# A change to a kernel

A Trainium2 kernel in raw Bass. Each change is traced through the code before it is run; then its result is given, and at the end why.

## The inputs

From the reference program:

~~~python
D_MODEL = 1024
BATCH = 1
SEQ = 256
DEPTH = 1
CONV_WIDTH = 512
CONV_KERNEL = 3
N_HEADS = 8
HEAD_DIM = 64
ATTN_WIDTH = N_HEADS * HEAD_DIM
MOBA_BLOCK = 256
MOBA_TOPK = 3
QUERY_CHUNK = 32
N_GROUPS = 4
EXPERTS_PER_GROUP = 8
N_EXPERTS = N_GROUPS * EXPERTS_PER_GROUP
EXPERT_TOPK = 2
D_EXPERT = 256
LN_EPS = 1e-5
IN_COLS = 3 * CONV_WIDTH + 3 * ATTN_WIDTH + 2 * D_MODEL
SPLITS = [CONV_WIDTH, 2 * CONV_WIDTH, 3 * CONV_WIDTH,
          3 * CONV_WIDTH + ATTN_WIDTH, 3 * CONV_WIDTH + 2 * ATTN_WIDTH,
          3 * CONV_WIDTH + 3 * ATTN_WIDTH, 3 * CONV_WIDTH + 3 * ATTN_WIDTH + D_MODEL]
kernel_name = 'hybrid_conv_moba_hmoe'
_drawn_inputs = setup_inputs
def setup_inputs(seed: int = 0) -> dict:
    key = jax.random.key(seed)
    ks = jax.random.split(key, 16)
    beta = (8.0 * DEPTH) ** -0.25
    nrm = lambda k, shape, sc: jax.random.normal(k, shape, jnp.float32) * sc
    ones = lambda n: jnp.ones((n,), jnp.float32)
    col_scale = jnp.concatenate([
        ones(CONV_WIDTH), ones(CONV_WIDTH), beta * ones(CONV_WIDTH),
        ones(ATTN_WIDTH), ones(ATTN_WIDTH), beta * ones(ATTN_WIDTH), ones(2 * D_MODEL)])
    return {
        'x': nrm(ks[0], (BATCH, SEQ, D_MODEL), 1.0),
        'w_in': nrm(ks[1], (DEPTH, D_MODEL, IN_COLS), D_MODEL ** -0.5) * col_scale,
        'conv_w': nrm(ks[2], (DEPTH, CONV_KERNEL, CONV_WIDTH), CONV_KERNEL ** -0.5),
        'w_out_conv': nrm(ks[3], (DEPTH, CONV_WIDTH, D_MODEL), beta * CONV_WIDTH ** -0.5),
        'w_out_attn': nrm(ks[4], (DEPTH, ATTN_WIDTH, D_MODEL), beta * ATTN_WIDTH ** -0.5),
        'w_o': nrm(ks[5], (DEPTH, D_MODEL, D_MODEL), beta * D_MODEL ** -0.5),
        'ln1_g': 1.0 + nrm(ks[6], (DEPTH, D_MODEL), 0.02),
        'ln1_b': nrm(ks[7], (DEPTH, D_MODEL), 0.02),
        'w_router_group': nrm(ks[8], (DEPTH, D_MODEL, N_GROUPS), D_MODEL ** -0.5),
        'w_router_expert': nrm(ks[9], (DEPTH, D_MODEL, N_EXPERTS), D_MODEL ** -0.5),
        'w_gate': nrm(ks[10], (DEPTH, N_EXPERTS, D_MODEL, D_EXPERT), beta * D_MODEL ** -0.5),
        'w_up': nrm(ks[11], (DEPTH, N_EXPERTS, D_MODEL, D_EXPERT), beta * D_MODEL ** -0.5),
        'w_down': nrm(ks[12], (DEPTH, N_EXPERTS, D_EXPERT, D_MODEL), beta * D_EXPERT ** -0.5),
        'ln2_g': 1.0 + nrm(ks[13], (DEPTH, D_MODEL), 0.02),
        'ln2_b': nrm(ks[14], (DEPTH, D_MODEL), 0.02),
    }
def setup_inputs(seed=0):
    import zlib
    import numpy as np
    out = dict(_drawn_inputs(seed))
    spreads = {}
    factors = {'ln1_b': 2.755, 'ln2_g': 7.51, 'ln2_b': 7.873, 'ln1_g': 2.675}
    for name, (base, spread) in spreads.items():
        noise = np.random.default_rng([zlib.crc32(name.encode()), seed]).standard_normal(out[name].shape)
        drawn = base * np.exp(spread * noise) if base else spread * noise
        out[name] = __import__('jax').numpy.asarray(drawn.astype(out[name].dtype))
    for name, factor in factors.items():
        out[name] = (out[name] * factor).astype(out[name].dtype)
    return out
~~~

## The kernel

This version passes the check below. Parts that the changes do not touch are left out, as marked.

~~~python
import numpy as np
import concourse.bass as bass
from concourse import mybir
from contextlib import ExitStack
F32 = mybir.dt.float32
F32R = mybir.dt.float32r
BF16 = mybir.dt.bfloat16
I32 = mybir.dt.int32
ALU = mybir.AluOpType
ACT = mybir.ActivationFunctionType
AX = mybir.AxisListType
P = 128
SEQ, DM = 256, 1024
TT = SEQ // P
KC = DM // P
CW, AW = 512, 512
CC = CW // P
NH, HD = 8, 64
NG, EPG, DE = 4, 8, 256
NE = NG * EPG
FC = DE // P
QE = 4
NQ = NE // QE
SLOTS = P // QE
NL = NG + NE
EPS = 1e-5
ALPHA = 2.0 ** 0.25
SCALE = HD ** -0.5
MASKED = -1e30
MAX_ROUNDS = NQ + TT * SEQ // SLOTS
N_CONSTS = 11
N_SMALL = 16 * 7
FAR = 1000000
COL_B, COL_C, COL_X, COL_Q, COL_K, COL_V = (CW * i for i in range(6))
COL_GA = 3 * CW + 3 * AW
COL_GB = COL_GA + DM
GRP = 2 * P
NRAW, NSPL = 2, 4
HALF = 512
X1_PARTS = TT
Y_PIECES = ((4, 0, HALF), (5, HALF, HALF + HALF // 2), (6, HALF + HALF // 2, DM))
NY = len(Y_PIECES)
WARM_X, WARM_UNIT, WARM_NORM = 4, 4, 4
WARM_ROUND = 4, 3
WARM_LAST = 2, 4, 6
WARM_ROUTE = 9
KHALF = KC // 2
KPARTS = ((0, 1), (1, 2), (2, KHALF), (KHALF, 6), (6, KC))
XG_BANK = 4, 7, 5, 4, 7
GATE_PARTS = ((0, 2), (2, KHALF), (KHALF, KC))
NK = len(KPARTS)
def hybrid_block(nc, x, w_in, conv_w, w_out_conv, w_out_attn, w_o, ln1_g, ln1_b,
# ... lines 53 to 68 left out
    with ctx:
        def sb(name, shape, dt=F32, where=ctx):
            return where.enter_context(nc.sbuf_tensor(name, shape, dt))
        def sem(name):
            return ctx.enter_context(nc.semaphore(name))
# ... lines 74 to 89 left out
        ident = sb("ident", [P, P])
# ... lines 91 to 125 left out
        x1T = sb("x1T", [P, KC, SEQ], where=x1T_scope)
        x1T_scope.close()
        mix_scope = ExitStack()
        xh = sb("xh", [P, KC, SEQ], F32R, mix_scope)
        xl = sb("xl", [P, KC, SEQ], F32R, mix_scope)
# ... lines 131 to 133 left out
        wl = sb("wl", [P, NSPL, KC * P], F32R, mix_scope)
        mix_scope.close()
        gu1 = sb("gu1", [P, QE, 2, KC, DE])
        z_scope = ExitStack()
        zh = sb("zh", [P, CC, SEQ], F32R, z_scope)
        zl = sb("zl", [P, CC, SEQ], F32R, z_scope)
        z_scope.close()
        dn_z_scope = ExitStack()
        dn_z = sb("dn_z", [P, FC, DM], where=dn_z_scope)
        dn_z_scope.close()
        lng = sb("lng", [P, DM])
        lnb = sb("lnb", [P, DM])
        o_scope = ExitStack()
        oh = sb("oh", [P, CC, SEQ], F32R, o_scope)
        ol = sb("ol", [P, CC, SEQ], F32R, o_scope)
        o_scope.close()
        dn_o_scope = ExitStack()
        dn_o = sb("dn_o", [P, FC, DM], where=dn_o_scope)
        dn_o_scope.close()
        ln_row = sb("ln_row", [P, 2, DM])
        y_scope = ExitStack()
        yh = sb("yh", [P, 2, SEQ], F32R, y_scope)
        yl = sb("yl", [P, 2, SEQ], F32R, y_scope)
        y_scope.close()
        lT_scope = ExitStack()
        lT = sb("lT", [P, TT, P], where=lT_scope)
        lT_scope.close()
        xg_scope = ExitStack()
        xg = sb("xg", [P, KC, P], where=xg_scope)
        xg_scope.close()
        tab_scope = ExitStack()
        sb("tab_gap", [P, KHALF * P], where=tab_scope)
        rounds_f = sb("rounds_f", [P, 4, 16], where=tab_scope)
        passed = sb("passed", [P, MAX_ROUNDS + 1, NQ], where=tab_scope)
        chosen = sb("chosen", [P, TT, NE], BF16, tab_scope)
        quad_f = sb("quad_f", [P, MAX_ROUNDS + 1], where=tab_scope)
        rounds_i = sb("rounds_i", [P, 1, 16], I32, tab_scope)
        tab_scope.close()
        h_scope = ExitStack()
        hs = sb("hs", [P, DE], where=h_scope)
        sb("h_gap", [P, DM - DE - FC * P], where=h_scope)
        hT = sb("hT", [P, FC, P], where=h_scope)
        h_scope.close()
        ys = sb("ys", [P, DM])
        comb_scope = ExitStack()
        hot = sb("hot", [P, TT, 2, NE], BF16, comb_scope)
        part = sb("part", [P, TT, NE], where=comb_scope)
        share = sb("share", [P, 2, TT, NG + 1], where=comb_scope)
        comb_scope.close()
        sg_scope = ExitStack()
        sg = sb("sg", [P, DE], where=sg_scope)
        sg_scope.close()
        yt1_scope = ExitStack()
        yt1 = sb("yt1", [P, SEQ], where=yt1_scope)
        yt1_scope.close()
        put = sb("put", [P, SEQ])
        raw1_scope = ExitStack()
        raw1 = sb("raw1", [P, KC * GRP], where=raw1_scope)
        raw1_scope.close()
        x1p = sb("x1p", [P, TT, KC, P])
        sig_scope = ExitStack()
        sig = sb("sig", [P, 2, 2 * SEQ], where=sig_scope)
        sig_scope.close()
        offs_scope = ExitStack()
        offs = sb("offs", [P, TT, NL], where=offs_scope)
        sb("offs_gap", [P, DM - TT * NL], where=offs_scope)
        route_scope = ExitStack()
        wr_scope = ExitStack()
        wr = sb("wr", [P, KC, 2 * NL], where=wr_scope)
        rsum_b = sb("rsum_b", [P, 2 * NL], where=wr_scope)
        wr_scope.close()
        rt_scope = ExitStack()
        rt = sb("rt", [P, 4, TT, NL], where=rt_scope)
        top = sb("top", [P, TT, 8], where=rt_scope)
        top_id = sb("top_id", [P, TT, 8], mybir.dt.uint32, rt_scope)
        sb("rt_gap", [P, 336], where=rt_scope)
        before = sb("before", [P, P], BF16, route_scope)
        ones_b = sb("ones_b", [P, P], BF16, route_scope)
        zeros_b = sb("zeros_b", [P, P], BF16, route_scope)
        expert_id = sb("expert_id", [P, NE], mybir.dt.uint32, route_scope)
        group_key = sb("group_key", [P, NG], where=route_scope)
        neg_mean = sb("neg_mean", [P, TT], where=route_scope)
        both = sb("both", [P, NL], where=route_scope)
        sb("route_gap", [P, 88], where=route_scope)
        round_id = sb("round_id", [P, MAX_ROUNDS + 1], where=route_scope)
        route_scope.close()
        rt_scope.close()
        offs_scope.close()
        dn_r = sb("dn_r", [P, FC, DM])
        bank = [ctx.enter_context(nc.psum_tensor(f"bank{i}", [P, HALF], F32)) for i in range(8)]
        gu = [gu0, gu1]
        raw = [raw0, raw1]
        yt = [yt0, yt1]
        dn_early = [dn_z, dn_o, dn_x, dn_r]
        NE_EARLY = len(dn_early)
        result = gu0[:, 0, 0, :, :].rearrange("p k c -> p (k c)").rearrange("p (t d) -> p t d", t=TT)
# ... lines 230 to 282 left out
        nmax_done = sem("nmax_done")
        moment_done = sem("moment_done")
        rstd_done = sem("rstd_done")
        z_sb = [sem(f"z_sb{t}") for t in range(TT)]
        neg_mean_done = sem("neg_mean_done")
        x1p_done = sem("x1p_done")
        acc_done = sem("acc_done")
        wrb_done = sem("wrb_done")
        bias_ps = sem("bias_ps")
        bias_read = sem("bias_read")
        x1_done = sem("x1_done")
        x1T_ps = sem("x1T_ps")
        parts_ps = sem("parts_ps")
        lT_done = sem("lT_done")
        logit_ps = sem("logit_ps")
        gexp_in = sem("gexp_in")
        gexp_done = sem("gexp_done")
        routed = sem("routed")
        chosen_done = sem("chosen_done")
        offs_read = sem("offs_read")
        rank_ps = sem("rank_ps")
        rank_read = sem("rank_read")
        rounds_done = sem("rounds_done")
        quads_done = sem("quads_done")
        y_link = sem("y_link")
        rstd2_done = sem("rstd2_done")
# ... lines 309 to 332 left out
        lead = [("ga", 0), ("gb", 0), ("ca", 0)]
        NA = len(phase_a)
        PB = NA + len(lead)
        JP = KC // 2
        START = {"q": COL_Q, "k": COL_K, "v": COL_V, "cc": COL_C, "cx": COL_X, "cb": COL_B,
                 "ga": COL_GA, "gb": COL_GB}
        sequence = (phase_a + lead
                    + [x for j in range(JP - 1) for x in (("ga", j + 1), ("gb", j + 1), ("ca", j + 1), ("wo", j))]
                    + [("wo", JP - 1)])
        UNITS = 2 * len(sequence)
        U0 = 2 * PB
        UPJ = 8
        APART_AT = P // 2
        AHEAD = NSPL - 2
        UA = 12
        LAST_PROBS = UA + 3 * CC
        assert UPJ % NSPL == 0 and UNITS == U0 + UPJ * (JP - 1) + 2
        def unit(n):
            return sequence[n // 2][0], 2 * sequence[n // 2][1] + n % 2
        def evacuated(n):
            mine = ("q", "k", "v", "cc")
            on_act = unit(n)[0] in mine
            return on_act, sum((unit(m)[0] in mine) == on_act for m in range(n + 1))
        block = ctx.enter_context(nc.Block())
        @block.sync
        def _(sp):
# ... lines 359 to 374 left out
            def load_gu(h, q, experts=range(QE), parts=range(2)):
                for c in parts:
                    for e in experts:
                        sp.dma_start(gu[h][:, e, c, :, :],
                                     (wg_v, wu_v)[c][:, bass.ds(q * QE + e, 1), :, :]).then_inc(gu_in[h], 16)
            def load_dn_early(i, rows=slice(0, FC)):
                sp.dma_start(dn_early[i][:, rows, :], wd_v[:, QE + i, rows, :]).then_inc(dn_early_in, 16)
            def load_dn_one(q, e):
                sp.dma_start(dn[:, bass.ds(e, 1), :, :],
                             wd_v[:, bass.ds(q * QE + e, 1), :, :]).then_inc(dn_in[q % 2], 16)
            def load_dn(q):
                for e in range(QE):
                    load_dn_one(q, e)
            def load_dn_cols(i, q):
                _, lo, hi = Y_PIECES[i]
                if i == 0:
                    for j in range(FC):
                        sp.dma_start(dn[:, :, j, lo:hi],
                                     wd_v[:, q * QE:(q + 1) * QE, j, lo:hi]).then_inc(dn_left_in[j], 16)
                    sp.dma_start(dn[:, :, 0, hi:DM],
                                 wd_v[:, q * QE:(q + 1) * QE, 0, hi:DM]).then_inc(dn_first_rows_in, 16)
                else:
                    sp.dma_start(dn[:, :, 1, lo:hi],
                                 wd_v[:, q * QE:(q + 1) * QE, 1, lo:hi]).then_inc(dn_cols_in[i], 16)
            def load_last_gu(c):
                for e in range(QE):
                    for i in range(2 if c and e == QE - 1 else 1):
                        ks = slice(i * KHALF, (i + 1) * KHALF) if c and e == QE - 1 else slice(0, KC)
                        sp.dma_start(gu[(NQ - 1) % 2][:, e, c, ks, :],
                                     (wg_v, wu_v)[c][:, (NQ - 1) * QE + e, ks, :]
                                     ).then_inc(last_up_end if i else last_gu_in[c][e], 16)
# ... lines 406 to 433 left out
            load_pair(n % NRAW, *sequence[n])
            sp.wait_ge(unit_done, UNITS - 6)
            load_gu(1, 1, [0], parts=[1])
            sp.wait_ge(lo_done, UNITS - 2)
            load_gu(1, 1, [1], parts=[0])
            sp.wait_ge(unit_done, UNITS - 4)
            load_dn_early(0)
            load_dn_early(1)
            sp.wait_ge(unit_done, UNITS - 2)
            load_gu(1, 1, [2, 3], parts=[0])
            sp.wait_ge(acc_done, 2 * TT)
            load_gu(1, 1, [3], parts=[1])
            sp.wait_ge(parts_ps, TT)
            load_gu(1, 1, [2], parts=[1])
            sp.wait_ge(offs_read, TT)
            load_dn_early(3, slice(0, 1))
            sp.wait_ge(x1p_done, TT)
            load_gu(1, 1, [0], parts=[0])
            sp.wait_ge(rank_ps, 1)
            sp.wait_ge(gexp_in, 1)
            load_dn_early(3, slice(1, FC))
            def through(q):
                return sp.value_load(bounds[0:1, bass.ds(q, 1)], min_val=1, max_val=MAX_ROUNDS)
            sp.wait_ge(rounds_done, 1)
            over = through(1)
# ... lines 459 to 493 left out
        def _(pool):
            linked = [0]
            def link(ins):
                linked[0] += 1
                ins.then_inc(pool_link, 1)
                pool.wait_ge(pool_link, linked[0])
            def const(ins):
                ins.then_inc(consts, 1)
            link(pool.memset(ident[:, :], 0.0))
            pool.affine_select(out=ident[:, :], in_=ident[:, :], compare_op=ALU.not_equal, fill=1.0,
# ... lines 504 to 526 left out
            for dst, src in ((convw[:, :, 0], convw_v[:, :, 0]), (convw[:, :, 1], convw_v[:, :, 1]),
                             (convw[:, :, 2], convw_v[:, :, 2]), (gcol[:, :], gcol_v), (bcol[:, :], bcol_v),
                             (wrg[:, :, :], wrg_v), (wre[:, :, :], wre_v)):
                pool.dma_start(dst, src, allow_slow_non_contiguous=True).then_inc(small_in, 16)
            pool.wait_ge(consts, N_CONSTS)
            for t in range(TT):
# ... lines 533 to 543 left out
            for t in range(TT):
                into = x1n[:, t, :].rearrange("q (p k) -> q k p", k=KC)
                link(pool.tensor_tensor(into, x1p[:, t, :, :], by_chunk[0], ALU.mult))
                pool.tensor_tensor(into, into, by_chunk[1], ALU.add).then_inc(x1_done, 1)
            pool.wait_ge(x1_done, X1_PARTS)
            for i, v in enumerate((ln2_g, ln2_b)):
# ... lines 550 to 558 left out
        def _(act):
            def high(n, j=None):
                pair, s, more = n // 2, n % NSPL, 0 if j is None else j
                if n % 2 == 0:
                    act.wait_ge(raw_in[pair % NRAW], more * 16 * UPJ // NRAW
                                + 32 * (pair // NRAW + (pair % NRAW > 0)))
                if n >= NSPL:
                    by_pair = n % 2 == 0 and unit(n - NSPL)[0] == "v"
                    act.wait_ge(unit_done, more * UPJ + n - NSPL + 1 + by_pair)
                act.activation(wh[:, s, :].rearrange("p (k c) -> p k c", k=KC),
                               raw[pair % NRAW][:, :].rearrange("p (k c) -> p k c", k=KC)
                               [:, :, n % 2 * P:(n % 2 + 1) * P], ACT.Copy).then_inc(hi_done, 1)
# ... lines 571 to 592 left out
            def x_high(b):
                t, g = b // 2, b % 2
                act.wait_ge(xT_ps, b + 1)
                act.activation(xh[:, g * KHALF:(g + 1) * KHALF, t * P:(t + 1) * P],
                               bank[b][:, :].rearrange("p (k s) -> p k s", k=KHALF),
                               ACT.Copy).then_inc(xh_done, 1)
            def gates(done, halves=range(2)):
                for m in halves:
                    act.wait_ge(unit_done, done + m + 1)
                    act.activation(sig[:, m, :], bank[4 + m][:, :], ACT.Sigmoid).then_inc(sig_done, 1)
            for b in range(2 * TT):
                x_high(b)
            for n in range(2):
                for h in range(2):
                    act.wait_ge(first_in[h], 16)
                    ks = slice(h * KC // 2, (h + 1) * KC // 2)
                    ins = act.activation(wh[:, n, :].rearrange("p (k c) -> p k c", k=KC)[:, ks, :],
                                         raw0[:, :].rearrange("p (k c) -> p k c", k=KC)
                                         [:, ks, n * P:(n + 1) * P], ACT.Copy)
                    ins.then_inc(hi_done if h else first_hi, 1)
            for n in range(U0):
                kind, c = unit(n)
# ... lines 615 to 644 left out
            def y_high(j, m):
                act.wait_ge(y_done, 2 * j + m + 1)
                act.wait_ge(unit_done, UPJ * j + U0 + m - 1)
                act.activation(yh[:, m, :], yt[m][:, :], ACT.Copy).then_inc(yh_done, 1)
# ... lines 649 to 673 left out
            def take_gathered(n):
                for i in range(3):
                    act.wait_ge(xg_ps, NK * n - (NK - 1) + i)
                    lo = KPARTS[i][0]
                    for k in range(*KPARTS[i]):
                        act.activation(xg[:, k, :], bank[XG_BANK[i]][:, (k - lo) * P:(k - lo + 1) * P], ACT.Identity,
                                       scale=gcol[:, k:k + 1], bias=bcol[:, k:k + 1]).then_inc(xg_a, 1)
# ... lines 681 to 703 left out
            for t in range(TT):
                act.wait_ge(rstd2_done, t + 1)
                act.activation(by_rstd[:, t, :], ident[:, :], ACT.Copy, scale=rstd[:, t:t + 1]).then_inc(diag_done, 1)
                if t == 0:
                    act.wait_ge(diag_done, 1)
# ... lines 709 to 716 left out
        def _(dve):
            linked = [0]
            def link(ins):
                linked[0] += 1
                ins.then_inc(dve_link, 1)
                dve.wait_ge(dve_link, linked[0])
            def low(n, j=None):
                pair, s, more = n // 2, n % NSPL, 0 if j is None else j
                dve.wait_ge(hi_done, more * UPJ + n + 1)
                dve.tensor_tensor(wl[:, s, :].rearrange("p (k c) -> p k c", k=KC),
                                  raw[pair % NRAW][:, :].rearrange("p (k c) -> p k c", k=KC)
                                  [:, :, n % 2 * P:(n % 2 + 1) * P],
                                  wh[:, s, :].bitcast(F32).rearrange("p (k c) -> p k c", k=KC),
                                  ALU.subtract).then_inc(lo_done, 1)
            def attention(i):
                c = i // 3
                if i % 3 == 0 and c < CC:
                    for j in range(2):
# ... lines 735 to 737 left out
                        dve.scalar_tensor_tensor(
                            sc[:, j, :, :], dist[:, :, :], float(2.0 ** (-8.0 * (2 * c + j + 1) / NH)),
                            bank[j][:, 0:3 * P].rearrange("p (b k) -> p b k", b=3),
                            ALU.mult, ALU.add).then_inc(score_sb, 1)
                    for j in range(2):
                        dve.wait_ge(score_sb, 2 * c + j + 1)
                        dve.tensor_reduce(nmax[:, j, 0:1], sc[:, j, 0, :], AX.X, ALU.max, negate=True)
                        dve.tensor_reduce(nmax[:, j, 1:2], sc[:, j, 1:3, :], AX.XY, ALU.max,
                                          negate=True).then_inc(nmax_done, 1)
                if i % 3 == 1 and c < CC:
                    dve.wait_ge(exp_done, 2 * c + 2)
# ... lines 749 to 758 left out
            def x_low(b):
                t, g = b // 2, b % 2
                ks, cols = slice(g * KHALF, (g + 1) * KHALF), slice(t * P, (t + 1) * P)
                dve.wait_ge(xh_done, b + 1)
                dve.tensor_tensor(xl[:, ks, cols], bank[b][:, :].rearrange("p (k s) -> p k s", k=KHALF),
                                  xh[:, ks, cols].bitcast(F32), ALU.subtract).then_inc(xl_done, 1)
            for b in range(2 * TT):
                x_low(b)
            for n in range(2):
                for h in range(2):
                    dve.wait_ge(hi_done if h else first_hi, n + 1)
                    ks = slice(h * KC // 2, (h + 1) * KC // 2)
                    ins = dve.tensor_tensor(wl[:, n, :].rearrange("p (k c) -> p k c", k=KC)[:, ks, :],
                                            raw0[:, :].rearrange("p (k c) -> p k c", k=KC)
                                            [:, ks, n * P:(n + 1) * P],
                                            wh[:, n, :].bitcast(F32).rearrange("p (k c) -> p k c", k=KC)[:, ks, :],
                                            ALU.subtract)
                    ins.then_inc(lo_done if h else first_lo, 1)
            for n in range(2, NSPL):
                low(n)
            def scale_router():
                dve.wait_ge(consts, N_CONSTS)
                dve.wait_ge(small_in, N_SMALL)
                dve.tensor_tensor(both[:, :], ident[:, 0:NL], ident[:, APART_AT:APART_AT + NL], ALU.add)
                for v, cols in ((wrg, slice(0, NG)), (wre, slice(NG, NL))):
                    for w, o in ((gcol, 0), (bcol, NL)):
                        ins = dve.tensor_tensor(wr[:, :, o + cols.start:o + cols.stop], v[:, :, :],
                                                w[:, :].unsqueeze(2).to_broadcast([P, KC, cols.stop - cols.start]),
                                                ALU.mult)
                link(ins)
                dve.tensor_reduce(rsum_b[:, :], wr[:, :, :].rearrange("p k c -> p c k"), AX.X,
                                  ALU.add).then_inc(wrb_done, 1)
            for n in range(U0):
                kind, c = unit(n)
                src = bank[4 + n % 2][:, 0:SEQ]
                u, cv = u_t[:, c % 2, :], cv_t[:, c % 2, :]
# ... lines 795 to 823 left out
            def y_chunk(j, m, done):
                dve.wait_ge(unit_done, done + m + 1)
                dve.wait_ge(sig_done, 2 * j + m + 1)
                dve.tensor_tensor(sig[:, m, :], sig[:, m, :], bank[6 + m][:, :],
                                  ALU.mult).then_inc(y_link, 1)
                dve.wait_ge(y_link, 2 * j + m + 1)
                dve.tensor_tensor(yt[m][:, :], sig[:, m, 0:SEQ], sig[:, m, SEQ:2 * SEQ],
                                  ALU.add).then_inc(y_done, 1)
            def y_low(j, m):
                dve.wait_ge(yh_done, 2 * j + m + 1)
                dve.tensor_tensor(yl[:, m, :], yt[m][:, :], yh[:, m, :].bitcast(F32),
                                  ALU.subtract).then_inc(yl_done, 1)
            for m in range(2):
                y_chunk(0, m, U0 - 2)
            def add_x(t, h):
                dve.wait_ge(unit_done, U0 + UPJ)
                dve.scalar_tensor_tensor(bank[2 * t + h][:, :], x1[:, t, h * HALF:(h + 1) * HALF], ALPHA,
                                         bank[2 * t + h][:, :], ALU.mult, ALU.add).then_inc(seeded, 1)
            for j in range(JP - 1):
                for i in range(UPJ):
# ... lines 844 to 852 left out
            def variance(t):
                link(dve.bn_aggr(moments[:, t, :], stats[:, t, :, :]))
                dve.tensor_scalar(moments[:, t, 1:2], moments[:, t, 1:2], EPS, None,
                                  ALU.add).then_inc(moment_done, 1)
            dve.wait_ge(bias_ps, 1)
            dve.tensor_copy(rsum_b[:, :], bank[4][:, 0:2 * NL]).then_inc(bias_read, 1)
            for t in range(TT):
                dve.wait_ge(z_sb[t], 1)
                dve.bn_stats(stats[:, t, 0, :], zx[:, t, 0:HALF])
                dve.wait_ge(z_sb[t], 2)
                link(dve.bn_stats(stats[:, t, 1, :], zx[:, t, HALF:DM]))
                variance(t)
            dve.memset(rounds_f[:, :, :], 0.0)
            dve.wait_ge(rstd_done, 2)
            dve.scalar_tensor_tensor(neg_mean[:, :], moments[:, :, 0], -1.0, rstd[:, :],
                                     ALU.mult, ALU.mult).then_inc(neg_mean_done, 1)
            def take_parts(t):
                dve.wait_ge(parts_ps, t + 1)
                dve.tensor_copy(lT[:, t, :], bank[4 + t][:, 0:P]).then_inc(lT_done, 1)
            take_parts(0)
            dve.wait_ge(neg_mean_done, 1)
            dve.wait_ge(bias_read, 1)
            for t in range(TT):
                ins = dve.scalar_tensor_tensor(offs[:, t, :], rsum_b[:, 0:NL], neg_mean[:, t:t + 1],
                                               rsum_b[:, NL:2 * NL], ALU.mult, ALU.add)
            take_parts(1)
            link(ins)
            def over(v, n):
                return v.unsqueeze(2).to_broadcast([P, TT, n])
            def first_max(v, key, n, top, eq, hot, scratch, op=ALU.is_equal):
                link(dve.tensor_reduce(top, v, AX.X, ALU.max))
                for t in range(TT):
                    ins = dve.scalar_tensor_tensor(eq[:, t, :], v[:, t, :], top[:, t:t + 1], key,
                                                   ALU.is_ge, ALU.mult)
                link(ins)
                link(dve.tensor_reduce(scratch, eq, AX.X, ALU.max))
                link(dve.tensor_tensor(hot, eq, over(scratch, n), op))
            logit = rt[:, 0, :, :]
            gl, el = logit[:, :, 0:NG], logit[:, :, NG:NL]
            masked = rt[:, 1, :, 0:NE]
            hot1, hot2, top1, top2 = hot[:, :, 0, :], hot[:, :, 1, :], top[:, :, 0], top[:, :, 1]
            geq, gother = (rt[:, i, 0, 0:TT * NG].rearrange("p (t g) -> p t g", g=NG) for i in (2, 3))
            gtop, tmp, gsum, w1, w2 = (rs[:, i, :] for i in range(5))
            dve.wait_ge(logit_ps, 1)
            for t in range(TT):
                ins = dve.scalar_tensor_tensor(logit[:, t, :], bank[4][:, t * NL:(t + 1) * NL],
                                               rstd[:, t:t + 1], offs[:, t, :], ALU.mult, ALU.add
                                               ).then_inc(offs_read, 1)
            dve.wait_ge(offs_read, TT)
            first_max(gl, group_key[:, :], NG, gtop, geq, gother, tmp, ALU.not_equal)
            link(dve.scalar_tensor_tensor(masked.rearrange("p t (g e) -> p t g e", g=NG),
                                          gother.unsqueeze(3).to_broadcast([P, TT, NG, EPG]), MASKED,
                                          el.rearrange("p t (g e) -> p t g e", g=NG), ALU.mult, ALU.add))
            for t in range(TT):
                ins = dve.max(top[:, t, :], masked[:, t, :])
            link(ins)
            for t in range(TT):
                ins = dve.max_index(top_id[:, t, :], top[:, t, :], masked[:, t, :])
            link(ins)
            dve.tensor_tensor(hot[:, :, :, :], expert_id[:, :].unsqueeze(1).unsqueeze(1).to_broadcast(
                [P, TT, 2, NE]), top_id[:, :, 0:2].unsqueeze(3).to_broadcast([P, TT, 2, NE]),
                ALU.is_equal).then_inc(routed, 1)
            dve.wait_ge(routed, 1)
            dve.tensor_tensor(chosen[:, :, :], hot1, hot2, ALU.add).then_inc(chosen_done, 1)
            dve.tensor_tensor(e_in[:, :, 0:NG], gl, over(gtop, NG), ALU.subtract)
            dve.tensor_tensor(e_in[:, :, NG], top2, top1, ALU.subtract).then_inc(gexp_in, 1)
            dve.wait_ge(chosen_done, 1)
            dve.wait_ge(rank_ps, 1)
            ranks = bank[5][:, 0:TT * NE].rearrange("p (t n) -> p t n", t=TT)
            link(dve.scalar_tensor_tensor(rank[:, :, :], ranks, float(FAR), chosen[:, :, :], ALU.add, ALU.mult))
            counts = bank[5][0:1, TT * NE:(TT + 1) * NE].rearrange("p (q e) -> p q e", q=NQ)
            rf, ri = rounds_f[0:1, :, :], rounds_i[0:1, 0, 0:NQ]
            def pick_slots(quad):
                for t in range(TT):
                    dve.tensor_tensor(pick[:, t, :, :],
                                      slot_id[:, :].unsqueeze(1).to_broadcast([P, QE, SLOTS]),
                                      rank[:, t, bass.ds(quad * QE, QE)].unsqueeze(2).to_broadcast(
                                          [P, QE, SLOTS]), ALU.is_equal).then_inc(pick_done, 1)
# ... lines 931 to 947 left out
            def take_gathered(n):
                for i in range(3, NK):
                    dve.wait_ge(xg_ps, NK * n - (NK - 1) + i)
                    lo = KPARTS[i][0]
                    for k in range(*KPARTS[i]):
                        dve.tensor_scalar(xg[:, k, :], bank[XG_BANK[i]][:, (k - lo) * P:(k - lo + 1) * P],
                                          gcol[:, k:k + 1], bcol[:, k:k + 1], ALU.mult, ALU.add).then_inc(xg_v, 1)
            dve.wait_ge(gexp_done, 1)
            link(dve.tensor_reduce(gsum, e_out[:, :, 0:NG], AX.X, ALU.add))
# ... lines 957 to 962 left out
            def weigh_slots(n, quad):
                dve.wait_ge(pick_done, 2 * n)
                for t in range(TT):
                    dve.tensor_tensor(pick[:, t, :, :], pick[:, t, :, :],
                                      comb[:, t, bass.ds(quad * QE, QE)].unsqueeze(2).to_broadcast(
                                          [P, QE, SLOTS]), ALU.mult).then_inc(pickw_done, 1)
                dve.tensor_scalar(rank[:, :, bass.ds(quad * QE, QE)], rank[:, :, bass.ds(quad * QE, QE)],
                                  float(-SLOTS), None, ALU.add).then_inc(round_link, 1)
            def compute(c, coming):
                dve.wait_ge(sg_done, c + 1)
                dve.tensor_tensor(sg[:, :], sg[:, :], bank[6][:, 0:DE],
                                  ALU.mult).then_inc(round_link, 1)
                dve.wait_ge(round_link, 2 * c + 2)
                dve.wait_ge(gu_ps, c + 1)
                dve.tensor_tensor(hs[:, :], sg[:, :], bank[5][:, 0:DE],
                                  ALU.mult).then_inc(bank_free[6], 1)
                dve.wait_ge(put_ps, c + 1)
                pick_slots(coming)
            def take_y(c):
                b, lo, hi = Y_PIECES[1]
                dve.wait_ge(y_ps, NY * c + 2)
                dve.tensor_copy(ys[:, lo:hi], bank[b][:, 0:hi - lo]).then_inc(y_taken[1], 1)
# ... lines 985 to 1009 left out
            def centre(dst, t, h):
                cols = slice(h * HALF, (h + 1) * HALF)
                return dve.scalar_tensor_tensor(dst, bank[2 * t + h][:, :], moments[:, t, 0:1], lng[:, cols],
                                                ALU.subtract, ALU.mult)
            def finish(t, h):
                cols = slice(h * HALF, (h + 1) * HALF)
                dve.scalar_tensor_tensor(result[:, t, cols], result[:, t, cols], rstd[:, t:t + 1], lnb[:, cols],
                                         ALU.mult, ALU.add).then_inc(result_done[t][h], 1)
            dve.wait_ge(moment_done, 2 * TT)
            link(centre(result[:, 0, HALF:DM], 0, 1))
# ... lines 1020 to 1025 left out
        def _(pe):
            def low_words(n):
                s = n % NSPL
                return (wh[:, s, :].rearrange("p (k c) -> p k c", k=KC),
                        wl[:, s, :].rearrange("p (k c) -> p k c", k=KC))
            def product(dst, n, ks, high_in, low_in):
                h, l = low_words(n)
                for i, k in enumerate(ks):
                    for w, v in ((h, high_in), (h, low_in), (l, high_in)):
                        mm = pe.matmul(dst, w[:, k, :], v[:, i, :], start=(i == 0 and w is h and v is high_in),
                                       stop=(i == len(ks) - 1 and w is l))
                return mm
# ... lines 1038 to 1054 left out
            def late_low_product(dst, n):
                h, l = low_words(n)
                pe.wait_ge(hi_done, n + 1)
                for k in range(KC):
                    for v in (xh, xl):
                        pe.matmul(dst, h[:, k, :], v[:, k, :], start=(k == 0 and v is xh), stop=False)
                pe.wait_ge(lo_done, n + 1)
                for k in range(KC):
                    mm = pe.matmul(dst, l[:, k, :], xh[:, k, :], start=False, stop=(k == KC - 1))
                return mm
            def zero_sums():
                for b in range(2 * TT):
                    mm = pe.matmul(bank[b][:, :], zeros_b[:, :],
                                   zeros_b[:, :].unsqueeze(1).to_broadcast([P, HALF // P, P]),
                                   start=True, stop=True, skip_group_check=True)
                return mm
            def add_residual():
                for t in range(TT):
                    for h in range(2):
                        pe.matmul(bank[2 * t + h][:, :], ident[:, :], x1n[:, t, h * HALF:(h + 1) * HALF],
                                  start=False, stop=True, skip_group_check=True).then_inc(added, 1)
            def branches(n, j, m):
                pe.wait_ge(lo_done, UPJ * j + n + 1)
                if m == 0:
                    pe.wait_ge(ol_done, CC)
                    pe.wait_ge(zl_done, CC)
                product(bank[6 + m][:, 0:SEQ], n, range(CC), zh, zl)
                product(bank[6 + m][:, SEQ:2 * SEQ], n, range(CC, KC), oh, ol).then_inc(unit_done, 1)
            def attention(i):
# ... lines 1084 to 1093 left out
                if i % 3 == 0 and c < CC:
# ... lines 1095 to 1099 left out
                    for j in range(2):
                        hp = slice(HD * j, HD * (j + 1))
                        pe.matmul(bank[j][:, P:3 * P], qT[hp, c, P:SEQ], kT[hp, c, :],
                                  start=True, stop=True).then_inc(score_ps, 1)
                if i % 3 == 2 and 1 <= c <= CC:
                    d = c - 1
# ... lines 1106 to 1118 left out
            def stay_warm(n, b=7):
                for _ in range(n):
                    pe.matmul(bank[b][:, 0:P], ident[:, :], ident[:, :], start=True, stop=True)
# ... lines 1122 to 1131 left out
            for n in range(U0):
# ... lines 1133 to 1169 left out
                if n == LAST_PROBS:
                    attention(n - UA)
            def merge(j, m, at, final=False):
                n = U0 + at + m
                pe.wait_ge(lo_done, UPJ * j + n + 1)
# ... lines 1175 to 1200 left out
            pe.wait_ge(sig_done, 2 * JP)
            pe.wait_ge(wrb_done, 1)
            pe.matmul(bank[4][:, 0:2 * NL], ones[:, :], rsum_b[:, :], start=True, stop=True).then_inc(bias_ps, 1)
            for m in range(2):
                merge(JP - 1, m, 0, m == 1)
            def transpose_tile(t):
                pe.wait_ge(z_sb[t], 2)
                for k in range(KC):
                    mm = pe.transpose(bank[4 + 2 * t + k // 4][:, (k % 4) * P:(k % 4 + 1) * P],
                                      zx[:, t, k::KC], ident[:, :])
                    if k % 4 == 3:
                        mm.then_inc(x1T_ps, 1)
            def logit_parts(t):
                for k in range(KC):
                    if t and k % KHALF == 0:
                        pe.wait_ge(bank_free[6 + k // KHALF], 1)
                    at = APART_AT * (k % 2)
                    mm = pe.matmul(bank[4 + t][at:at + NL, 0:P], wr[:, k, 0:NL], x1T[:, k, t * P:(t + 1) * P],
                                   start=(k < 2), stop=(k >= KC - 2), skip_group_check=True)
                mm.then_inc(parts_ps, 1)
            def logits(t):
                pe.wait_ge(lT_done, t + 1)
                return pe.matmul(bank[4][:, t * NL:(t + 1) * NL], lT[:, t, :], both[:, :],
                                 start=True, stop=True, skip_group_check=True)
            pe.wait_ge(bias_read, 1)
            transpose_tile(0)
            transpose_tile(1)
            for b in (4, 5):
                pe.wait_ge(bank_free[b], 1)
            logit_parts(0)
            logit_parts(1)
            logits(0)
            logits(1).then_inc(logit_ps, 1)
            pe.wait_ge(moment_done, TT)
            zero_sums()
            stay_warm(WARM_ROUTE)
            pe.wait_ge(routed, 1)
            for n, tiles in enumerate(([(before, 0)], [(ones_b, 0), (before, 1)], [(ones_b, 0), (ones_b, 1)])):
                for w, t in tiles:
                    for i in range(2):
                        mm = pe.matmul(bank[5][:, n * NE:(n + 1) * NE], w[:, :], hot[:, t, i, :],
                                       start=((w, t) == tiles[0] and i == 0), stop=((w, t) == tiles[-1] and i == 1))
            mm.then_inc(rank_ps, 1)
            def gather(c, parts):
                for i in parts:
# ... lines 1246 to 1257 left out
            def dn_loaded(q):
                if q == 1:
                    pe.wait_ge(dn_early_in, 16 * (NE_EARLY + 1))
                else:
                    pe.wait_ge(dn_in[q % 2], 16 * QE * ((q - q % 2) // 2 + 1 - q % 2))
            def dn_of(q, e):
                if (q, e) == (3, 0):
                    return dn_r
                return dn_early[e] if q == 1 else dn[:, e, :, :]
            def quad(q, first, half, loads, last_quad):
                    w = gu[half]
                    end = pe.alloc_register(f"end{q}")
                    with pe.Fori(first, end) as c:
# ... lines 1271 to 1335 left out
                        def scatter(i, tiles=range(TT)):
                            _, lo, hi = Y_PIECES[i]
                            pe.wait_ge(y_taken[i], c + 1)
                            if i == 0:
                                pe.wait_ge(put_done, c + 1)
                            for t in tiles:
                                pe.matmul(bank[2 * t + lo // HALF][:, lo % HALF:lo % HALF + hi - lo],
                                          put[:, t * P:(t + 1) * P], ys[:, lo:hi], start=False, stop=True,
                                          skip_group_check=True).then_inc(added, 1)
                        if last_quad:
                            down(0, [0])
# ... lines 1347 to 1374 left out
            pe.matmul(bank[4][:, :], by_mean[:, 0, :], less_scaled, start=False, stop=True,
                      skip_group_check=True).then_inc(normed_ps[0], 1)
            pe.wait_ge(diag_done, 3)
            pe.wait_ge(centred_done, 1)
            pe.matmul(bank[7][:, :], by_rstd[:, 1, :], centred, start=False, stop=True,
                      skip_group_check=True).then_inc(normed_ps[1], 1)
_INS = ['x', 'w_in', 'conv_w', 'w_out_conv', 'w_out_attn', 'w_o', 'ln1_g', 'ln1_b',
        'w_router_group', 'w_router_expert', 'w_gate', 'w_up', 'w_down', 'ln2_g', 'ln2_b']
def kernel(**inputs):
# ... lines 1384 to 1389 left out
    for name in _INS:
        a = _np.ascontiguousarray(inputs[name])
        arrays[f"in_{name}"] = a
        args.append(nc.dram_tensor(f"in_{name}", a.shape, _mybir.dt.from_np(a.dtype),
                                   kind="ExternalInput").ap())
    args.append(nc.dram_tensor("out_0", (1, SEQ, DM), _mybir.dt.float32, kind="ExternalOutput").ap())
# ... lines 1396 to 1399 left out
~~~

## The check

Each version is built for the chip and then run in the instruction-level simulator with its race detector on. The run must end, and the outputs must be finite and agree with the reference within bounds. A version can fail by a data race, a semaphore race, a deadlock, NaN or inf, wrong values, a read of memory that it has not written, or a refusal by the build. The simulator fills memory that was never written with NaN and refuses most reads of bytes that still belong to an earlier tile. The race detector takes semaphore waits and drains, with what follows from them, as order. Queue order serves between TensorE's matmuls and transposes, except in the row-tile case below; on another engine it does not order a compute instruction's write after an earlier compute instruction's read, whatever the distance. It also counts as data races, when nothing orders them, two engines on one PSUM bank and 32-partition quadrant, reads included; two matmuls from different row tiles of one tiling mode into one bank and quadrant; and two Pool instructions in which different Q7 cores both read or both write the same 16 partitions, the cores being counted from each operand's start partition. A wait on an engine's compute instruction covers its earlier compute instructions. Most reads of SBUF or PSUM bytes last written under another tensor's name are refused, padding included.

## Change 1, to the kernel above

~~~diff
--- before.py
+++ after.py
@@ -155,9 +155,6 @@
         yh = sb("yh", [P, 2, SEQ], F32R, y_scope)
         yl = sb("yl", [P, 2, SEQ], F32R, y_scope)
         y_scope.close()
-        lT_scope = ExitStack()
-        lT = sb("lT", [P, TT, P], where=lT_scope)
-        lT_scope.close()
         xg_scope = ExitStack()
         xg = sb("xg", [P, KC, P], where=xg_scope)
         xg_scope.close()
@@ -213,8 +210,7 @@
         expert_id = sb("expert_id", [P, NE], mybir.dt.uint32, route_scope)
         group_key = sb("group_key", [P, NG], where=route_scope)
         neg_mean = sb("neg_mean", [P, TT], where=route_scope)
-        both = sb("both", [P, NL], where=route_scope)
-        sb("route_gap", [P, 88], where=route_scope)
+        sb("route_gap", [P, 128], where=route_scope)
         round_id = sb("round_id", [P, MAX_ROUNDS + 1], where=route_scope)
         route_scope.close()
         rt_scope.close()
@@ -292,8 +288,6 @@
         bias_read = sem("bias_read")
         x1_done = sem("x1_done")
         x1T_ps = sem("x1T_ps")
-        parts_ps = sem("parts_ps")
-        lT_done = sem("lT_done")
         logit_ps = sem("logit_ps")
         gexp_in = sem("gexp_in")
         gexp_done = sem("gexp_done")
@@ -342,7 +336,6 @@
         UNITS = 2 * len(sequence)
         U0 = 2 * PB
         UPJ = 8
-        APART_AT = P // 2
         AHEAD = NSPL - 2
         UA = 12
         LAST_PROBS = UA + 3 * CC
@@ -443,7 +436,7 @@
             load_gu(1, 1, [2, 3], parts=[0])
             sp.wait_ge(acc_done, 2 * TT)
             load_gu(1, 1, [3], parts=[1])
-            sp.wait_ge(parts_ps, TT)
+            sp.wait_ge(logit_ps, TT)
             load_gu(1, 1, [2], parts=[1])
             sp.wait_ge(offs_read, TT)
             load_dn_early(3, slice(0, 1))
@@ -779,7 +772,6 @@
             def scale_router():
                 dve.wait_ge(consts, N_CONSTS)
                 dve.wait_ge(small_in, N_SMALL)
-                dve.tensor_tensor(both[:, :], ident[:, 0:NL], ident[:, APART_AT:APART_AT + NL], ALU.add)
                 for v, cols in ((wrg, slice(0, NG)), (wre, slice(NG, NL))):
                     for w, o in ((gcol, 0), (bcol, NL)):
                         ins = dve.tensor_tensor(wr[:, :, o + cols.start:o + cols.stop], v[:, :, :],
@@ -866,16 +858,11 @@
             dve.wait_ge(rstd_done, 2)
             dve.scalar_tensor_tensor(neg_mean[:, :], moments[:, :, 0], -1.0, rstd[:, :],
                                      ALU.mult, ALU.mult).then_inc(neg_mean_done, 1)
-            def take_parts(t):
-                dve.wait_ge(parts_ps, t + 1)
-                dve.tensor_copy(lT[:, t, :], bank[4 + t][:, 0:P]).then_inc(lT_done, 1)
-            take_parts(0)
             dve.wait_ge(neg_mean_done, 1)
             dve.wait_ge(bias_read, 1)
             for t in range(TT):
                 ins = dve.scalar_tensor_tensor(offs[:, t, :], rsum_b[:, 0:NL], neg_mean[:, t:t + 1],
                                                rsum_b[:, NL:2 * NL], ALU.mult, ALU.add)
-            take_parts(1)
             link(ins)
             def over(v, n):
                 return v.unsqueeze(2).to_broadcast([P, TT, n])
@@ -893,9 +880,9 @@
             hot1, hot2, top1, top2 = hot[:, :, 0, :], hot[:, :, 1, :], top[:, :, 0], top[:, :, 1]
             geq, gother = (rt[:, i, 0, 0:TT * NG].rearrange("p (t g) -> p t g", g=NG) for i in (2, 3))
             gtop, tmp, gsum, w1, w2 = (rs[:, i, :] for i in range(5))
-            dve.wait_ge(logit_ps, 1)
             for t in range(TT):
-                ins = dve.scalar_tensor_tensor(logit[:, t, :], bank[4][:, t * NL:(t + 1) * NL],
+                dve.wait_ge(logit_ps, t + 1)
+                dve.scalar_tensor_tensor(logit[:, t, :], bank[4 + t][:, 0:NL],
                                                rstd[:, t:t + 1], offs[:, t, :], ALU.mult, ALU.add
                                                ).then_inc(offs_read, 1)
             dve.wait_ge(offs_read, TT)
@@ -1210,27 +1197,20 @@
                                       zx[:, t, k::KC], ident[:, :])
                     if k % 4 == 3:
                         mm.then_inc(x1T_ps, 1)
-            def logit_parts(t):
+            def logits(t):
                 for k in range(KC):
                     if t and k % KHALF == 0:
                         pe.wait_ge(bank_free[6 + k // KHALF], 1)
-                    at = APART_AT * (k % 2)
-                    mm = pe.matmul(bank[4 + t][at:at + NL, 0:P], wr[:, k, 0:NL], x1T[:, k, t * P:(t + 1) * P],
-                                   start=(k < 2), stop=(k >= KC - 2), skip_group_check=True)
-                mm.then_inc(parts_ps, 1)
-            def logits(t):
-                pe.wait_ge(lT_done, t + 1)
-                return pe.matmul(bank[4][:, t * NL:(t + 1) * NL], lT[:, t, :], both[:, :],
-                                 start=True, stop=True, skip_group_check=True)
+                    mm = pe.matmul(bank[4 + t][:, 0:NL], x1T[:, k, t * P:(t + 1) * P], wr[:, k, 0:NL],
+                                   start=(k == 0), stop=(k == KC - 1))
+                mm.then_inc(logit_ps, 1)
             pe.wait_ge(bias_read, 1)
             transpose_tile(0)
             transpose_tile(1)
             for b in (4, 5):
                 pe.wait_ge(bank_free[b], 1)
-            logit_parts(0)
-            logit_parts(1)
             logits(0)
-            logits(1).then_inc(logit_ps, 1)
+            logits(1)
             pe.wait_ge(moment_done, TT)
             zero_sums()
             stay_warm(WARM_ROUTE)
~~~

### Trace

1. The diff, hunk by hunk.
 - `lT_scope` and `lT` ([P, 2, 128] F32, 1024 B per partition) are removed.
 - `both` ([P, 36]) is removed, and `route_gap` grows from 88 to 128 floats.
 - The semaphores `parts_ps` and `lT_done`, and the constant `APART_AT`, are removed.
 - On the SP queue `wait_ge(parts_ps, TT)` becomes `wait_ge(logit_ps, TT)`, ahead of a load into `gu1` expert 2, part 1.
 - `scale_router` loses the write of `both`.
 - On DVE `take_parts` and its two calls go. They waited on `parts_ps` and copied banks 4 and 5 into `lT`.
 - The DVE logit loop now waits `logit_ps >= t + 1` for each tile and reads `bank[4 + t][:, 0:NL]`. It still writes `logit[:, t, :]`.
 - On PE `logit_parts` and the old `logits` become one `logits(t)`: 8 matmuls into `bank[4 + t][:, 0:36]`, with `x1T` stationary and `wr` moving, and one increment of `logit_ps` per tile.

2. SBUF layout around `lT`. The scope opened and closed at once, and `xg` ([P, 8, 128], 4096 B) was placed next from the same base. So `lT` added nothing that stayed allocated, and removing it moves no later name. Closed.

3. SBUF layout around `both`. The old bytes are 36 * 4 = 144 and 88 * 4 = 352, 496 in all, against 512 now. Does `round_id` move? With 32-byte padding 144 becomes 160, and 160 + 352 = 512, so it stays. Even without padding it would move by only 16 B inside a scratch scope. No name is read from the gap. Closed.

4. New matmul operands. `x1T[:, k, t*P:(t+1)*P]` is a [128, 128] F32 stationary operand and `wr[:, k, 0:NL]` a [128, 36] F32 moving one. The output is 128 partitions by 36 fp32 columns, 144 B of one 2 KiB bank. The product is that of `x1T`, as the stationary operand, and `wr`, with tokens on the partitions, which is the form the DVE line needs, since `rstd[:, t:t+1]` is one value per token. The old path formed two partial sums transposed and added them through `both`, giving the same [token, logit] result. Values agree.

5. Accumulation group. For t=0, k=0 has `start=True`, k=1..6 accumulate and k=7 stops and increments `logit_ps` to 1. For t=1 the same happens in bank 5, with the count ending at 2. The two groups sit in different banks, so neither clears the other's bits. The Trainium skill's PSUM page states that a first matmul clears the bits over its own 2 KiB bank only. Closed.

6. Who last used banks 4 and 5? `transpose_tile(0)` writes banks 4 and 5, and `transpose_tile(1)` writes 6 and 7. PE waits `bank_free[4]` and `bank_free[5]` before `logits(0)`, so both evacuations precede the new writes. For t=1, k=0 waits `bank_free[6]` and k=4 waits `bank_free[7]`, so the second tile of `x1T` is in place. The release of the banks is in left-out lines, but these waits are the ones the old `logit_parts` had. While DVE reads bank 4 for tile 0, PE writes bank 5, then banks 0 to 3 in `zero_sums`; none of these is bank 4. The warm-up writes bank 7. Rank matmuls write bank 5 only after `routed`, which follows both logit reads. No bank conflict there.

7. The SP wait. `logit_ps` reaches 2 at the last matmul of `logits(1)`, after the last read of `x1T`. `gu1` is allocated from the base of the closed `mix_scope`, the same base as `x1T`, so the load may overlay `x1T`; the wait covers all of its reads. `offs_read` at TT still comes after both logit instructions. Both increments come from PE in order, so no mixed increments meet this wait. Closed.

8. The DVE offsets. Without `take_parts`, the two writes of `offs[:, t, :]` are followed directly by `link(ins)`, which waits for the last and so covers the first. `neg_mean_done` and `bias_read` are waited before them. Closed.

9. The DVE logit loop against memory. Its target is `logit = rt[:, 0, :, :]`. Where does `rt` lie? `wr_scope` holds `wr` ([P, 8, 72], 576 floats, 2304 B) and `rsum_b` (72 floats, 288 B), together 2592 B, and then `wr_scope.close()`. Next `rt = sb("rt", [P, 4, TT, NL], where=rt_scope)` is allocated from the same base. Then `top` (64 B), `top_id` (64 B) and `rt_gap` (1344 B) follow `rt`'s 1152 B: 2624 B, just enough to carry the next names past the end of `rsum_b`. So `rt` starts on the first byte of `wr`.

10. Which bytes meet? `logit[:, 0, :]` is `rt` floats 0 to 35. `wr[:, 0, 0:NL]` is `wr` floats 0 to 35. `logit[:, 1, :]` is floats 36 to 71, the second half of `wr[:, 0, :]`, which logit matmuls do not read. So tile 0's logit write covers exactly the moving operand of every k=0 logit matmul.

11. Is the write ordered after the last k=0 read? DVE's trips: t=0 waits `logit_ps >= 1`, then writes floats 0 to 35; t=1 waits `logit_ps >= 2`, then writes floats 36 to 71. The first increment belongs to `logits(0)`, k=7. On PE the next work is `logits(1)`: the wait on `bank_free[6]`, then the matmul with k=0 reading `wr[:, 0, 0:36]`. That read is issued after the matmul whose increment released DVE, and nothing before DVE's first write waits on it.

12. Could another earlier DVE wait cover it? The nearest waits ahead of it are `rstd_done`, `neg_mean_done`, `bias_read`, the link after `offs` and `logit_ps >= 1`, behind older ones such as `bias_ps` and `z_sb`. None is raised by `logits(1)` or by a later PE instruction. PE in turn waits on nothing from this DVE write. The architecture page of the Trainium skill says the engines run in parallel and are ordered only by semaphores. The pair is therefore unordered on every schedule.

13. Why did the old code escape? Its `logit_ps` was raised once, after both `logit_parts` calls, so all reads of `wr` were over before DVE wrote `rt`. The split into one increment per tile removes that cover for tile 0's write.

14. If the write lands before the read in simulated time, the matmul would also read bytes last written under the name `rt`. That depends on timing: PE can normally issue `logits(1)` k=0 right after k=7 of tile 0, while DVE first has to see the semaphore. The unordered pair exists either way.

15. Forecast. The arithmetic, banks, SP wait and layout hold. The one fault found is the write of `logit[:, 0, :]` over `wr[:, 0, 0:NL]` while `logits(1)` may read it, a write-after-read between DVE and PE on SBUF. A data race is expected first, with a refused read as the less likely face of the same fault.

Verdict before the run: it fails with a data race (chance of passing: 4 in 100).

### Result

The version failed with a data race.

~~~text
RaceCondition: Single-core race (core 0)
WRITE(rt) without proper synchronization with prior op READ(wr) which is PE instruction #1354, but this WRITE is only synchronized with PE instructions through #1353.
Prior Instruction I-2981 :  PE Matmult wait:S[bank_free6]>=1 out=[dt.float32@bank5_set:[[512, 128], [1, 36]]] in=[dt.float32@wr_set:[[576, 128], [1, 36]], dt.float32@x1T_set+128:[[2048, 128], [1, 128]]] start_tensor_calc=True stop_tensor_calc=False tile_size=(128, 128) tile_position=(0, 0) 
Current Instruction I-1233 : DVE TensorScalarPtr wait:S[logit_ps]>=1 out=[dt.float32@rt_set:[[288, 128], [1, 36]]] in=[dt.float32@bank4_set:[[512, 128], [1, 36]], dt.float32@rstd_set:[[2, 128], [1, 1]], dt.float32@offs_set:[[72, 128], [1, 36]]] op0=AluOpType.mult reverse0=False op1=AluOpType.add reverse1=False apply_transpose=False is_tensor_scalar_addr=False is_scalar_tensor_tensor=True is_tensor_tensor_scan=False negate_second_output=False  update:S[offs_read]++1
~~~

## Trying a fix

Steps 9 to 13 found this fault. DVE I-1233 is tile 0's logit write into `rt` after `logit_ps>=1`, PE #1353; PE I-2981, #1354, is `logits(1)` at k=0, writing bank5 and still reading `wr`. DVE must wait for `logit_ps` at TT before its first write.

~~~diff
--- before.py
+++ after.py
@@ -881,6 +881,6 @@
             geq, gother = (rt[:, i, 0, 0:TT * NG].rearrange("p (t g) -> p t g", g=NG) for i in (2, 3))
             gtop, tmp, gsum, w1, w2 = (rs[:, i, :] for i in range(5))
+            dve.wait_ge(logit_ps, TT)
             for t in range(TT):
-                dve.wait_ge(logit_ps, t + 1)
                 dve.scalar_tensor_tensor(logit[:, t, :], bank[4 + t][:, 0:NL],
                                                rstd[:, t:t + 1], offs[:, t, :], ALU.mult, ALU.add
~~~

Count 2 comes from the last matmul of `logits(1)`, so every read of `wr` precedes both logit writes, and later writes to `rt` and `top` follow. No printed PE wait up to that matmul needs the DVE logit loop, so no deadlock appears there, and no address or count changes. The remaining risk is order that the removed `parts_ps` and `lT_done` waits gave to left-out lines, a smaller one. Chance of passing: 90 in 100.

The patched version passed the check.

The run confirms that waiting for both tiles' logits ends the race; the patched version was not run on a chip. The patch cures the fault. It gives up the overlap of tile 0's logit write with `logits(1)`. The cause says "DVE must wait for `logit_ps` at TT", but placing `rt` off `wr` would also serve and could keep that overlap, though no run tested it.

## Why change 1 failed

The deciding rule comes from the check's statement: semaphore waits and what follows from them give order between engines. A wait for the first tile's completion covers only the PE work up to it. The Trainium skill's architecture page also says that engines are ordered only by semaphores.

Before the change, the single increment on `logits(1)` followed both `logit_parts` calls, which held all of PE's printed reads of `wr`. A chip has the same exposure: `logits(1)` also waits for `bank_free[6]`, so a late matmul could take logits as weights. Not run.

The trace in hindsight. Steps 9 to 12 decided it: the shared bytes, then the wait on 1 against a later k=0 read.

Step 6 rested in part on left-out lines for the releases of banks 4 to 7. The passing run settles that doubt for the simulator, along with steps 5 and 7. Step 14's refused read of `rt` bytes did not show in the run.

Step 7 gives a wrong reason: it says that `gu1` has the same base as `x1T`, but `x1T_scope` is opened in left-out lines. With one base, the load of expert 2, part 1, which starts 40960 B into `gu1`, could not meet the 8192 B of `x1T`. Its conclusion, that the wait covers all reads of `x1T`, holds wherever `x1T` lies.

To carry over. When a single completion increment is split into one per tile, check what the consumer's early write overlays: a closed scope may put its destination on an operand that later tiles' matmuls still read.
